# A change to a kernel

A Trainium2 kernel in Tile. Each change is traced through the code before it is run; then its result is given, and at the end why.

## The inputs

From the reference program:

~~~python
D_MODEL = 1024
BATCH = 1
SEQ = 512
DEPTH = 1
HEAD_DIM = 64
N_HEADS_FOX = 8
N_HEADS_MOBA = 8
FOX_WIDTH = N_HEADS_FOX * HEAD_DIM
MOBA_WIDTH = N_HEADS_MOBA * HEAD_DIM
MIX_WIDTH = FOX_WIDTH + MOBA_WIDTH
IN_WIDTH = 3 * FOX_WIDTH + 3 * MOBA_WIDTH + N_HEADS_FOX
Q_BLOCK = 128
MOBA_BLOCK = 256
MOBA_TOPK = 3
MOBA_Q_CHUNK = 64
NUM_BUCKETS = 32
MAX_DISTANCE = 128
N_EXPERTS = 32
TOP_K = 4
D_EXPERT = D_MODEL
SWIGLU_LIMIT = 7.0
SWIGLU_ALPHA = 1.702
EXPERT_ROW_BLOCK = 128
RMS_EPS = 1e-6
kernel_name = "hybrid_fox_moba_moe_block"
_drawn_inputs = setup_inputs
def setup_inputs(seed: int = 0) -> dict:
    key = jax.random.key(seed)
    ks = jax.random.split(key, 20)
    nrm = jax.random.normal
    f32 = jnp.float32
    return {
        "x": nrm(ks[0], (BATCH, SEQ, D_MODEL), f32),
        "c": nrm(ks[1], (BATCH, D_MODEL), f32),
        "w_ada": nrm(ks[2], (DEPTH, D_MODEL, 6 * D_MODEL), f32) * (0.5 * D_MODEL ** -0.5),
        "b_ada": nrm(ks[3], (DEPTH, 6 * D_MODEL), f32) * 0.01,
        "g_pre_mix": 1.0 + 0.05 * nrm(ks[4], (DEPTH, D_MODEL), f32),
        "g_post_mix": 1.0 + 0.05 * nrm(ks[5], (DEPTH, D_MODEL), f32),
        "w_in": nrm(ks[6], (DEPTH, D_MODEL, IN_WIDTH), f32) * D_MODEL ** -0.5,
        "b_forget": nrm(ks[7], (DEPTH, N_HEADS_FOX), f32) * 0.1,
        "rel_bias": nrm(ks[8], (NUM_BUCKETS, N_HEADS_MOBA), f32) * 0.5,
        "w_out": nrm(ks[9], (DEPTH, MIX_WIDTH, D_MODEL), f32) * MIX_WIDTH ** -0.5,
        "g_pre_ffn": 1.0 + 0.05 * nrm(ks[10], (DEPTH, D_MODEL), f32),
        "g_post_ffn": 1.0 + 0.05 * nrm(ks[11], (DEPTH, D_MODEL), f32),
        "w_router": nrm(ks[12], (DEPTH, D_MODEL, N_EXPERTS), f32) * D_MODEL ** -0.5,
        "b_router": nrm(ks[13], (DEPTH, N_EXPERTS), f32) * 0.01,
        "w_gate_up": nrm(ks[14], (DEPTH, N_EXPERTS, D_MODEL, 2 * D_EXPERT), f32) * D_MODEL ** -0.5,
        "b_gate_up": nrm(ks[15], (DEPTH, N_EXPERTS, 2 * D_EXPERT), f32) * 0.01,
        "w_down": nrm(ks[16], (DEPTH, N_EXPERTS, D_EXPERT, D_MODEL), f32) * D_EXPERT ** -0.5,
        "b_down": nrm(ks[17], (DEPTH, N_EXPERTS, D_MODEL), f32) * 0.01,
    }
def setup_inputs(seed=0):
    import zlib
    import numpy as np
    out = dict(_drawn_inputs(seed))
    spreads = {}
    factors = {'g_post_ffn': 3.962, 'b_router': 2.857, 'b_gate_up': 8.0, 'b_down': 8.0}
    for name, (base, spread) in spreads.items():
        noise = np.random.default_rng([zlib.crc32(name.encode()), seed]).standard_normal(out[name].shape)
        drawn = base * np.exp(spread * noise) if base else spread * noise
        out[name] = jnp.asarray(drawn.astype(out[name].dtype))
    for name, factor in factors.items():
        out[name] = (out[name] * factor).astype(out[name].dtype)
    return out
~~~

## The kernel

This version passes the check below. Parts that the changes do not touch are left out, as marked.

~~~python
import math
from contextlib import ExitStack
import numpy as np
import concourse.bacc as bacc
import concourse.bass as bass
import concourse.tile as tile
from concourse import mybir
from concourse.bass_utils import run_bass_kernel_spmd
F32 = mybir.dt.float32
F32R = mybir.dt.float32r
BF = mybir.dt.bfloat16
I32 = mybir.dt.int32
AF = mybir.ActivationFunctionType
OP = mybir.AluOpType
PSUM = bass.MemoryType.PSUM
S, D, NE = 512, 1024, 32
# ... lines 17 to 20 left out
RANK = [0] * NE
for _r, _p in enumerate(sorted(range(1, NE), key=lambda p: -CAP[p])):
    RANK[_p] = _r + 1
# ... lines 24 to 31 stand in the diff
    def __init__(self, nc):
        self.nc = nc
        self.pools = []
        self.srcs, self.tiles, self.where = [], {}, {}
# ... lines 36 to 38 left out
    def add(self, src, view):
        self.srcs.append((src, view))
        return len(self.srcs) - 1
# ... lines 42 to 48 left out
    def issue(self, most=1 << 30, eng=None):
        end = min(len(self.srcs), self.limit, self.issued + most)
        while self.issued < end:
# ... lines 52 to 60 left out
            self.tiles[self.issued] = v
            self.where[self.issued] = p
            self.issued += 1
    def take_in(self, i, tile, src):
        self.tiles[i] = tile
        self.nc.sync.dma_start(tile, src)
        self.where[i] = [None, 1, "", 1, True]
    def release(self, i, issue=True):
        self.where.pop(i)[3] -= 1
        del self.tiles[i]
        if issue:
            self.issue()
def kview(k):
    return lambda t: t.rearrange("p (k c) -> p k c", k=k)
def build(tc, io, dbg=None):
    nc = tc.nc
    with ExitStack() as ctx:
# ... lines 78 to 82 left out
        W = Loader(nc)
        W.add_pool(ring, 5, "raw")
        def wk(w, k0, nk, c0, ncol):
            return w[k0 * 128:(k0 + nk) * 128, c0:c0 + ncol].rearrange("(k p) c -> p k c", p=128)
        SH_M, SC_M, GT_M, SH_F, SC_F, GT_F = range(6)
        ada_ids, v_ids, qk_ids, wo_ids = {}, {}, {}, {}
        def add_ada(ch, half, kk):
            ada_ids[ch, half, kk] = W.add(wk(w_ada, 4 * kk, 4, ch * 1024 + half * 512, 512), kview(4))
        def add_v(g, half):
            v_ids[g, half] = W.add(wk(w_in, 4 * half, 4, 1024 + 1536 * g, 512), kview(4))
        def add_qk(q2, j):
            c0 = (0 if q2 < 2 else 1536) + 256 * (q2 % 2) + 512 * j
            qk_ids[q2, j] = W.add(wk(w_in, 0, 8, c0, 256), kview(8))
        def add_wo(k):
            wo_ids[k] = W.add(wk(w_out, 2 * k, 2, 0, 1024), kview(2))
        for q in range(4):
            for ch in (SC_M, SH_M):
                ada_ids[ch, q] = W.add(wk(w_ada, 0, 8, ch * 1024 + q * 256, 256), kview(8))
# ... lines 101 to 113 left out
                add_ada(ch, half, j)
        for k in range(4):
            add_wo(k)
# ... lines 117 to 130 stand in the diff
        def lazy_src(p, o):
            def src():
                if p not in sp_reg:
                    sp_reg[p] = expert_reg(p, mybir.EngineType.SP)
# ... lines 135 to 151 stand in the diff
        wsp = ph1.enter_context(tc.tile_pool(name="wsp", bufs=3))
        big = ph1.enter_context(tc.tile_pool(name="big", bufs=3))
        tri = big.tile([128, 512], F32, name="tri", tag="big", padded_shape=[128, 4096])
# ... lines 155 to 182 left out
        def rstd(ss, r):
# ... lines 184 to 186 left out
            nc.gpsimd.tensor_tensor(r, t, mh[:m].to_broadcast([m, n]), op=OP.pow)
# ... lines 188 to 193 left out
        selxd = tc.dram_tile([XSLOTS, NE], F32, name="selxd")
# ... lines 195 to 207 left out
        def mac_step(n=1):
            for _ in range(n):
                if not macs:
                    return
                ch, half, k = macs.pop(0)
                i = ada_ids[ch, half, k // 4]
                c = cond[:, k:k + 1]
                if k == 0:
                    mac[0] = long1.tile([128, 512], F32, name="acc", tag="acc", bufs=2)
                    nc.vector.tensor_scalar(mac[0], W.tiles[i][:, 0], c, None, op0=OP.mult)
                else:
                    nc.vector.scalar_tensor_tensor(mac[0], W.tiles[i][:, k % 4], c, mac[0], op0=OP.mult, op1=OP.add)
# ... lines 220 to 223 left out
        def ada_cols(psp, tag, bufs):
            while pend:
                ch, half, acc = pend.pop(0)
# ... lines 227 to 231 left out
        def split(raw, hi, lo, lo_eng=None):
            nc.scalar.activation(hi, raw, AF.Copy)
            (lo_eng or nc.gpsimd).tensor_tensor(lo, raw, hi.bitcast(F32), op=OP.subtract)
        wsplit = {}
        def qk_split(p, j):
            raw = W.tiles[qk_ids[p // 2, j]][:, :, 128 * (p % 2):128 * (p % 2) + 128]
            hi = wsp.tile([128, 8, 128], F32R, name="whi", tag="whi")
            lo = wsp.tile([128, 8, 128], F32R, name="wlo", tag="wlo")
            split(raw, hi, lo)
            if p % 2:
                W.release(qk_ids[p // 2, j])
            wsplit[p, j] = hi, lo
        with ExitStack() as st:
# ... lines 245 to 259 left out
            nc.sync.dma_start(bf_b, io["b_forget"].to_broadcast([128, 8]))
# ... lines 261 to 263 left out
            nc.sync.dma_start(br, io["b_router"].to_broadcast([128, 32]))
# ... lines 265 to 271 left out
            nc.scalar.activation(e, colT[:, 80:88], AF.Exp, scale=-1.0)
# ... lines 273 to 279 left out
            xT = big.tile([128, 8, 512], F32, name="xT", tag="big")
            junk = xT[:, 6:8].rearrange("p a b -> p (a b)")
            for t in range(4):
                nc.scalar.activation(junk, x_sb[:, t], AF.Square, accum_out=ss[:, t:t + 1])
                rstd(ss[:, t:t + 1], rs[:, t:t + 1])
                if t:
                    nc.scalar.activation(x_sb[:, t - 1], x_sb[:, t - 1], AF.Copy, scale=rs[:, t - 1:t])
            nc.scalar.activation(x_sb[:, 3], x_sb[:, 3], AF.Copy, scale=rs[:, 3:4])
            def x_transpose(k):
# ... lines 289 to 291 left out
                nc.scalar.activation(xT[:, k], px, AF.Copy)
            NPE = {SC_M: 3, SH_M: 2}
            aq, todo_q = {}, [(q, ch, k) for q in range(4) for ch in (SC_M, SH_M) for k in range(8 - NPE[ch])]
            def ada_macs(n):
                for _ in range(n):
                    q, ch, k = todo_q.pop(0)
                    if k == 0:
                        aq[q, ch] = xp.tile([128, 256], F32, name="accq", tag="accq", bufs=4)
                    a, w, c = aq[q, ch], W.tiles[ada_ids[ch, q]], cond[:, k:k + 1]
# ... lines 301 to 306 left out
            def ada_pool(q, ch):
                if not NPE[ch]:
                    return
                w = W.tiles[ada_ids[ch, q]]
                X = [128, 256]
                ts = xp.tile([128, 2, 256], F32, name="accp", tag="accp", bufs=2)
                for k in range(8 - NPE[ch], 8):
                    t = ts[:, k % 2]
                    nc.gpsimd.tensor_tensor(t, w[:, k], cond[:, k:k + 1].to_broadcast(X), op=OP.mult)
# ... lines 316 to 319 left out
            def ada_sums(q):
                ps = {}
                for ch in (SC_M, SH_M):
                    a = aq.pop((q, ch))
                    p = ps[ch] = ps1.tile([128, 2], F32, name="adaq", tag="adac", bufs=2)
                    parts = [aq.pop((q, ch, 1)), a] if NPE[ch] else [a]
# ... lines 326 to 345 left out
            def v_split(g, k, eng):
# ... lines 347 to 349 left out
                hi, lo = vsp[g, k // 2]
# ... lines 351 to 353 left out
            def v_mm(g, k):
                hi, lo = vsp[g, k // 2]
# ... lines 356 to 475 left out
        with ExitStack() as st:
# ... lines 477 to 481 left out
            def qk_proj(p, j):
                hi, lo = wsplit.pop((p, j))
# ... lines 484 to 612 left out
            def wo_split(k):
                if k < 3:
                    hi = wsp.tile([128, 1024], F32R, name="whi", tag="whi")
                    lo = wsp.tile([128, 1024], F32R, name="wlo", tag="wlo")
                elif k < 7:
                    if k == 3:
                        WO["t"] = long1.tile([128, 4, 2, 1024], F32R, name="hT", tag="hT")
                    hi, lo = WO["t"][:, k - 3, 0], WO["t"][:, k - 3, 1]
                else:
                    w = WO["w"]
                    hi, lo = w[:, 0:1024], w[:, 1024:2048]
# ... lines 624 to 633 left out
            def wo_mm(t, k, cs=(0, 1)):
# ... lines 635 to 637 left out
                hi, lo = WO[k]
# ... lines 639 to 670 left out
            for h in range(16):
# ... lines 672 to 703 left out
                if h == 10:
# ... lines 705 to 709 left out
                    nc.gpsimd.tensor_tensor(sw, wr, rowc[:, 2, :, None].to_broadcast([128, 8, 32]), op=OP.mult)
                    nc.vector.tensor_reduce(cst, sw.rearrange("p k e -> p e k"), axis=mybir.AxisListType.X, op=OP.add)
                if h == 11:
                    rows_out(0, 3, "T", 2)
                    pcs = ps2.tile([128, 32], F32, name="pcs", tag="T", bufs=2)
                    nc.tensor.matmul(pcs, ones.to_broadcast([128, 128]), cst, start=True, stop=True)
                    nc.vector.tensor_tensor(cst, pcs, br, op=OP.add)
                    nc.vector.tensor_tensor(wr, wr, rowc[:, 1, :, None].to_broadcast([128, 8, 32]), op=OP.mult)
# ... lines 718 to 730 left out
                if h == 3:
                    for t in range(5):
                        nc.sync.dma_start(accd[128 * t:128 * t + 128].rearrange("p (a b) -> p a b", b=128),
                                          zeros[:, None, :].to_broadcast([128, 8, 128]))
# ... lines 735 to 739 left out
        post = ctx.enter_context(tc.tile_pool(name="post", bufs=1, side="right", reuse_waits="tile"))
# ... lines 741 to 752 left out
        for b_ in range(1, NE + 1):
            if b_ == NE or CAP[b_] != CAP[a_] or RANK[b_] - b_ != RANK[a_] - a_:
# ... lines 755 to 770 left out
        nc.vector.tensor_copy(RT[:, :, :, 1], scol[:, 2:3, None].to_broadcast([128, 32, 4]))
# ... lines 772 to 779 left out
        oh = post.tile([128, 4, 4, 32], F32, name="oh")
        ag = post.tile([128, 4, 32], F32, name="ag")
# ... lines 782 to 784 left out
        with ExitStack() as st:
            pt_ = st.enter_context(tc.tile_pool(name="pt", bufs=1, side="right", reuse_waits="tile"))
# ... lines 787 to 789 left out
            def row_load(a):
                nc.sync.dma_start(rowb[:, a], rowd[a:a + 1].to_broadcast([128, 1024]))
            H = [slice(0, 512), slice(512, 1024)]
            xh = [long1.tile([128, 512], F32, name="acc", tag="acc", bufs=2) for _ in range(2)]
            rawt = pt_.tile([128, 2048], F32, name="rawt")
            xh = [rawt[:, H[0]], rawt[:, H[1]], pt_.tile([128, 512], F32, name="xh"), *xh]
# ... lines 796 to 808 left out
            def squares_x(t, c):
# ... lines 810 to 812 left out
                nc.vector.tensor_tensor_reduce(out=jb, in0=xt, in1=x, scale=1.0, scalar=0.0, op0=OP.mult, op1=OP.add,
                                               accum_out=ss[:, 2 + c:3 + c])
            def post_norm(t):
# ... lines 816 to 823 left out
                del SS[t], pso[t]
                xt = XP[:, t % 2]
                for c in range(2):
# ... lines 827 to 833 stand in the diff
                nc.vector.tensor_tensor(ss[:, 8:11], v[:, :, 0], v[:, :, 1], op=OP.add)
                nc.vector.tensor_scalar(ss[:, 8:9], ss[:, 8:9], 2.0, None, op0=OP.mult)
# ... lines 836 to 846 left out
            def norm_h(t):
# ... lines 848 to 853 left out
                if t < 2:
                    nc.scalar.activation(h2, xt, AF.Copy, scale=r[:, 1:2])
# ... lines 856 to 861 left out
            def post_T(t):
                xt, r = NR[t]
                hT2 = XP[:, 3].rearrange("p (k c) -> p k c", c=128)
                for c in range(2):
# ... lines 866 to 869 left out
                    nc.scalar.activation(hT2[:, 4 * c:4 * c + 4].rearrange("p a b -> p (a b)"), pt, AF.Copy)
# ... lines 871 to 878 left out
            def route_a(t):
                pl, r = pls.pop(t)
# ... lines 881 to 885 left out
                nc.vector.tensor_tensor(oh[:, t], iotaf[:, None, :32].to_broadcast([128, 4, 32]),
                                        i8[:, :4, None].to_broadcast([128, 4, 32]), op=OP.is_equal)
                with nc.allow_low_precision(reason="sums of 0s and one 1"):
                    nc.vector.tensor_reduce(At[:, t], oh[:, t].rearrange("p k e -> p e k"), axis=mybir.AxisListType.X,
# ... lines 890 to 896 left out
            def gate_exp():
                nc.vector.tensor_tensor(ge4, m8[:, :, 0:4], m8[:, :, 0:1].to_broadcast([128, 4, 4]), op=OP.subtract)
                nc.scalar.activation(ge4, ge4, AF.Exp)
            def gates():
                nc.vector.tensor_reduce(m8[:, :, 0], ge4, axis=mybir.AxisListType.X, op=OP.add)
                nc.vector.reciprocal(m8[:, :, 0], m8[:, :, 0])
                nc.vector.tensor_tensor(ge4, ge4, m8[:, :, 0:1].to_broadcast([128, 4, 4]), op=OP.mult)
                nc.vector.tensor_tensor(oh, oh, ge4[:, :, :, None].to_broadcast([128, 4, 4, 32]), op=OP.mult)
                nc.vector.tensor_reduce(ag, oh.rearrange("p t k e -> p t e k"), axis=mybir.AxisListType.X, op=OP.add)
                for j in range(3):
                    R = RT[:, :, :, 3 + j].rearrange("p e t -> p t e")
                    nc.vector.tensor_copy(R, ag)
                    if j < 2:
                        nc.vector.tensor_tensor(ag, ag, R, op=OP.subtract)
# ... lines 911 to 918 left out
            W.limit = moe_ids[1, 0]
# ... lines 920 to 957 left out
            mo1 = ctx.enter_context(tc.tile_pool(name="mo1", bufs=1, reuse_waits="tile"))
            bt = mo1.tile([96, 3072], BF, name="bt")
            nc.scalar.dma_start(bt, btd)
            xg = [mo1.tile([128, 1024], F32, name=f"xg{i}") for i in range(2)]
            nc.gpsimd.memset(xg[0], 0.0)
            def hi_lo(raw, rounded=True):
                hi = mo1.tile([128, 2048], F32R, name="mhi", tag="whi", bufs=4)
                lo = mo1.tile([128, 2048], F32R, name="mlo", tag="wlo", bufs=4)
                if rounded:
                    nc.scalar.activation(hi, raw, AF.Copy)
                return hi, lo
            def lo_part(eng, raw, hi, lo, a, b):
                eng.tensor_tensor(lo[:, a:b], raw[:, a:b], hi[:, a:b].bitcast(F32), op=OP.subtract)
            def first_raw(n):
                return W.tiles[moe_ids[0, n]].rearrange("p k c -> p (k c)")
# ... lines 973 to 975 left out
            W.release(moe_ids[0, 0], False)
# ... lines 977 to 989 left out
        mo = ctx.enter_context(tc.tile_pool(name="mo", bufs=2, reuse_waits="tile"))
        pm = ctx.enter_context(tc.tile_pool(name="pm", bufs=1, space=PSUM, reuse_waits="tile"))
        class Block:
            def __init__(self, weights, sel, tiles, whole=False):
                self.weights, self.sel, self.tiles, self.w = weights, sel, tiles, {}
                self.whole = whole
        class Tokens:
            def __init__(self, pos, R, slots, m=128, second=False, last=False, down="dn", whole=False):
                self.pos, self.R, self.slots, self.ps, self.a = pos, R, slots, {}, {}
                self.n, self.m, self.second = slots.shape[1], m, second
                self.side, self.last, self.down = self.n <= 64, last, "gu" if second else down
                self.whole = whole
        def stage_p(T, cols=slice(0, 6)):
            T.P = mo.tile([128, 4, 128], BF, name="P", tag="P")[:, :, :T.n]
            X = [128, 4, T.n]
            nc.vector.tensor_tensor(T.P, T.slots[:, None, :].to_broadcast(X), T.pos.to_broadcast(X), op=OP.is_equal)
            T.Rc = tokens_cols(T, cols)
        def tokens_cols(T, cols):
            R = mo.tile([128, 4, 6], BF, name="R", tag="R")
# ... lines 1009 to 1011 left out
        def slot_sums(T, R):
            n = R.shape[2]
            pr = pm.tile([128, 6], F32, name="pr", tag="tr", bufs=2)[:T.n, :n]
            for t in range(4):
                nc.tensor.matmul(pr, T.P[:, t], R[:, t], start=(t == 0), stop=(t == 3))
            sr = mo.tile([128, 6], F32, name="sr", tag="sr")[:T.n, :n]
            nc.vector.tensor_copy(sr, pr)
            return sr
        def stage_r(T, x):
            sr = slot_sums(T, T.Rc)
            T.g = mo.tile([128, 2], F32, name="g", tag="g", bufs=6)[:T.n]
            T.idx = mo.tile([128, 1], I32, name="idx", tag="idx", bufs=6)[:T.n]
# ... lines 1024 to 1034 left out
        def to_T(src, hi, lo):
            n, c = src.shape
            pt = pm.tile([128, 512], F32, name="ptr", tag="tr", bufs=2)
            pt = pt.rearrange("p (k n) -> p k n", n=n)[:, :c // 128]
            for k in range(c // 128):
                nc.tensor.transpose(pt[:, k], src[:, 128 * k:128 * k + 128], identf[:n, :n])
            nc.scalar.activation(hi, pt, AF.Copy)
            if lo is not None:
                nc.vector.tensor_tensor(lo, pt, hi.bitcast(F32), op=OP.subtract)
        class Parts:
            def __init__(self, t, n):
                self.side, self.whole = n <= 64, False
# ... lines 1047 to 1050 left out
            def halves(self, ks):
                return self.t[:, 0, ks], self.t[:, 1, ks]
            def mm(self, ps, kt, hi, lo, stop, start=False):
                if self.side:
                    x = self.both[:, kt]
                    p = [(x, hi), (x, lo)]
                else:
                    x, y = self.t[:, 0, kt], self.t[:, 1, kt]
                    p = [(x, hi), (x, lo), (y, hi)]
                for i, (x, w) in enumerate(p):
                    nc.tensor.matmul(ps, x, w, start=start and i == 0, stop=stop and i == len(p) - 1)
        class Whole:
            def __init__(self, t, n):
                self.whole = True
                self.t = t.rearrange("p a b -> p (a b)")[:, :8 * n].rearrange("p (k n) -> p k n", n=n)
            def halves(self, ks):
                return self.t[:, ks], None
            def mm(self, ps, kt, w):
                a = 64 * (kt % 2)
                nc.tensor.matmul(ps[a:a + 64], self.t[:, kt], w, start=kt < 2, stop=kt > 5)
        def parts_T(T, c, bufs):
            if T.whole:
                tag, X = (c + "Tn", [128, 16, 64]) if T.last and c == "a" else (c + "Tm", [128, 16, 128])
                return Whole(mo.tile(X, F32, name=c + "T", tag=tag, bufs=1 if tag == "aTn" else bufs), T.n)
            half = T.second or T.last and c == "a"
            X = [128, 16, 64 if half else 128]
            tag, bufs = (c + "Tn", 1) if half else (c + "Tm", bufs)
            return Parts(mo.tile(X, F32R, name=c + "T", tag=tag, bufs=bufs), T.n)
        def stage_x(T):
            T.xT = parts_T(T, "x", 2)
            m = 4 if T.n > 64 else 8
            for k in range(0, 8, m):
                to_T(T.x[:, 128 * k:128 * (k + m)], *T.xT.halves(slice(k, k + m)))
        def w_split(B, n):
            if B.whole:
                return
            raw, free = B.weights(n)
# ... lines 1088 to 1175 stand in the diff
        def position(p):
            def weights(n):
                i = moe_ids[p, n]
                return W.tiles[i].rearrange("p k c -> p (k c)"), lambda: W.release(i)
            return Block(weights, selb[:, p:p + 1], [], HALF[p])
        def tokens(p):
            e = expert_reg(p, mybir.EngineType.DVE) if p else 0
            es = bass.ds(e, 1) if p else slice(0, 1)
            pos = posT[:, es].rearrange("p a t -> p t a")
            R = RT[:, es].rearrange("p a t c -> p (a t) c")
            return [Tokens(pos, R, slot1[:, i:i + (64 if CAP[p] - i <= 64 else 128)], min(CAP[p] - i, 128), i > 0,
                           p == NE - 1, whole=HALF[p]) for i in range(0, CAP[p], 128)]
        def last_cols():
            T = blocks[NE - 1].tiles[0]
            for a in range(0, 128, 64):
                nc.vector.tensor_copy(last[a:a + T.m], T.g[:T.m, 0:1])
            p = T.pos[:, :, 0]
            nc.vector.tensor_scalar(keep, p, 0.0, None, op0=OP.is_equal)
            nc.vector.scalar_tensor_tensor(keep, p, float(T.m), keep, op0=OP.is_gt, op1=OP.add)
# ... lines 1195 to 1201 stand in the diff
            nc.vector.tensor_tensor(nx[:, 0:1], ncol[:, 0:1], nx[:, 0:1], op=OP.subtract)
            nc.vector.tensor_scalar(nx[:, 1:2], nx[:, 0:1], 0.0, None, op0=OP.is_gt)
            nc.vector.scalar_tensor_tensor(nx[:, 2:3], nx[:, 0:1], 128.0, nx[:, 1:2], op0=OP.is_gt, op1=OP.add)
            nc.vector.scalar_tensor_tensor(nx[:, 3:4], nx[:, 0:1], 256.0, nx[:, 2:3], op0=OP.is_gt, op1=OP.add)
            nc.vector.scalar_tensor_tensor(xb[:, 0:1], nx[:, 0:1], 384.0, nx[:, 3:4], op0=OP.is_gt, op1=OP.add)
            yield
            px = pm.tile([32, 3, 32], F32, name="px2", tag="tr", bufs=2)
# ... lines 1209 to 1215 stand in the diff
            jc = scol[0:32, 2:3]
            nc.vector.scalar_tensor_tensor(w, px[:, 2], 1.0 / 128, xs[:, 0], op0=OP.mult, op1=OP.subtract)
            nc.vector.tensor_scalar(w, w, jc, 128.0, op0=OP.add, op1=OP.mult)
            sel = mo.tile([32, 32], F32, name="selx", bufs=1)
            nc.vector.tensor_scalar(sel, xs[:, 0], jc, None, op0=OP.is_le)
            nc.vector.scalar_tensor_tensor(sel, xs[:, 1], jc, sel, op0=OP.is_gt, op1=OP.mult)
            nc.gpsimd.dma_start(selxd, sel)
            xv = mo.tile([32, 2], F32, name="xv", bufs=1)
            nc.vector.tensor_tensor(w, w, sel, op=OP.mult)
            nc.vector.tensor_reduce(xv[:, 0:1], w, axis=mybir.AxisListType.X, op=OP.add)
            nc.gpsimd.dma_start(m128d, xv[:, 0:1])
            nc.vector.tensor_tensor(w, iotaf[0:32], sel, op=OP.mult)
# ... lines 1228 to 1230 left out
            pe_ = pm.tile([1, 32], F32, name="pe", tag="tr", bufs=2)
# ... lines 1232 to 1234 left out
        blocks = [position(p) for p in range(NE)]
        last = mo.tile([128, 5], F32, name="last", bufs=1)
        last, keep = last[:, 0:1], last[:, 1:5]
        def prepare(p):
            blocks[p].tiles = tokens(p)
            for T in blocks[p].tiles:
                stage_p(T, slice(0, 6 if p else 3))
        def fetch(p):
            for T in blocks[p].tiles:
                x = xg[p % 2]
                if T.second:
                    x = mo.tile([128, 1024], F32, name="x2nd", tag="aTn", bufs=1)
# ... lines 1247 to 1253 stand in the diff
            nc.vector.tensor_scalar(less, key, ncol[:, 1:2], None, op0=OP.is_lt)
            pk = pm.tile([32, 1], F32, name="pk", tag="tr", bufs=2)
            nc.tensor.matmul(pk, less, onesb[:32, 0:1], start=True, stop=True)
            nc.vector.tensor_copy(ncol[:, 1:2], pk)
            nc.vector.tensor_scalar(onehot, rankr, ncol[:, 1:2], None, op0=OP.is_equal)
        def order():
            pk = pm.tile([96, 32], F32, name="pk", tag="tr", bufs=2)
            nc.tensor.matmul(pk, ecol.to_broadcast([32, 96]), onehot, start=True, stop=True)
# ... lines 1262 to 1265 left out
        def after(p, n, f, *a):
            later.setdefault((p, n), []).append((f, a))
        def each(f, p, *a):
            for T in blocks[p].tiles:
                f(T, *a)
        def parts(p, n, f, *a):
            at = seq.index((p, n))
            for k in range(3):
                def run(k=k):
                    for T in blocks[p].tiles:
                        for m in [k] if T.side and (p, n) != (NE - 2, 11) else [range(3), (), ()][k]:
                            f(T, *a, m)
                after(*seq[at + k], run)
        after(NE - 2, 8, last_cols)
# ... lines 1280 to 1293 stand in the diff
        split_to = 2
        prepare(0)
        fetch(0)
        W.issue(eng=nc.gpsimd)
        nc.vector.tensor_scalar(selb[:, 0:1], scol[0:96, 3:4], 0.0, None, op0=OP.is_equal)
        pc_ = pm.tile([32, 32], F32, name="pcnt", tag="tr", bufs=2)
# ... lines 1300 to 1302 left out
        pn = pm.tile([32, 1], F32, name="pn", tag="tr", bufs=2)
# ... lines 1304 to 1308 left out
        for n in (1, 2):
            lo_part(nc.vector, first_raw(n), *first[n], 0, LO_V)
            lo_part(nc.gpsimd, first_raw(n), *first[n], LO_V, 2048)
            W.release(moe_ids[0, n])
        nc.gpsimd.memset(xg[1], 0.0)
# ... lines 1314 to 1320 stand in the diff
            if i == 0:
                order()
                W.limit = len(W.srcs)
# ... lines 1324 to 1339 stand in the diff
            if i in (16, 18, 22):
                next(further)
        gt = W.take(W.slot())[:, 0:1024]
        nc.sync.dma_start(gt, rowd[3:4].to_broadcast([128, 1024]))
        nreg = nc.values_load(nxt, min_val=0, max_val=XSLOTS - 1)
        with tc.For_i(0, nreg, 1) as xj:
            xe = nc.values_load(eid[0:1, bass.ds(xj, 1)], engines=(mybir.EngineType.SP,), min_val=0, max_val=NE - 1)
            row = selxd[bass.ds(xj, 1)]
            sb = mo.tile([128, 33], F32, name="sb", bufs=1)
            nc.sync.dma_start(sb[:, 0:32], row.to_broadcast([128, 32]))
            nc.sync.dma_start(sb[:, 32:33], m128d[bass.ds(xj, 1)].to_broadcast([128, 1]))
            sc = mo.tile([96, 1], F32, name="sc", bufs=1)
            for i in range(3):
                nc.sync.dma_start(sc[32 * i:32 * i + 32], row.rearrange("a b -> b a"))
            scr = mo.tile([96, 1], BF, name="scr", bufs=1)
            nc.vector.tensor_copy(scr, sc)
            sb4 = sb[:, 0:32, None].to_broadcast([128, 32, 4])
            px = mo.tile([128, 1, 4], F32, name="px", bufs=1)
            Rx = mo.tile([128, 4, 6], BF, name="Rx", bufs=1)
# ... lines 1359 to 1365 stand in the diff
                    nc.vector.tensor_copy(Rx[:, :, 2 + i], rx)
                else:
# ... lines 1368 to 1374 stand in the diff
            stage_p(T)
            stage_r(T, xg[0])
            for n in range(2):
                w_split(B, n)
            stage_x(T)
            for n in range(12):
                if n + 2 < 12:
                    w_split(B, n + 2)
                w_mm(B, n)
# ... lines 1384 to 1390 stand in the diff
        acc = [acc[t // 2][:, t % 2] for t in range(4)]
        rows = slice(0, blocks[NE - 1].tiles[0].m)
        T = blocks[NE - 1].tiles[0]
# ... lines 1394 to 1409 left out
        B = blocks[NE - 1]
        for f in END:
            f, n = f[0], int(f[1:])
            if f == "m":
                w_mm(B, n)
                for g, a in later.get((NE - 1, n), ()):
                    g(*a)
            elif f == "q":
                stats(n)
            elif f == "o":
                scaled(n)
# ... lines 1421 to 1427 stand in the diff
                elif f == "b":
                    nc.vector.scalar_tensor_tensor(z[rows, h], ps[rows], last[rows], z[rows, h], op0=OP.mult, op1=OP.add)
                elif f == "c":
# ... lines 1431 to 1439 left out
_SHAPES = {
    "x": (S, D), "rows": (88, 128), "w_ada": (D, 6 * D), "w_in": (D, 3080), "b_forget": (1, 8), "rel_bias": (32, 8),
    "w_out": (D, D), "w_router": (D, NE), "b_router": (1, NE), "w_gate_up": (NE, D, 2 * D), "w_down": (NE, D, D),
    "b_moe": (NE, 3 * D), "onehot": (33, 640),
# ... lines 1444 to 1470 left out
~~~

## The check

Each version is built for the chip and then run in the instruction-level simulator with its race detector on. The run must end, and the outputs must be finite and agree with the reference within bounds. A version can fail by a data race, a semaphore race, a deadlock, NaN or inf, wrong values, a read of memory that it has not written, or a refusal by the build. The simulator fills memory that was never written with NaN and refuses most reads of bytes that still belong to an earlier tile. Tile gives a tile its slot at its first write; tiles of one tag take their slots in the order in which the code first writes them, while other ready work may be reordered; a deadlock over slots is found when the kernel is built. The race detector takes semaphore waits and drains, with what follows from them, as order. Queue order serves between TensorE's matmuls and transposes, except in the row-tile case below; on another engine it does not order a compute instruction's write after an earlier compute instruction's read, whatever the distance. It also counts as data races, when nothing orders them, two engines on one PSUM bank and 32-partition quadrant, reads included; two matmuls from different row tiles of one tiling mode into one bank and quadrant; and two Pool instructions in which different Q7 cores both read or both write the same 16 partitions, the cores being counted from each operand's start partition. A wait on an engine's compute instruction covers its earlier compute instructions. Most reads of SBUF or PSUM bytes last written under another tensor's name are refused, padding included.

## Change 1, to the kernel above

~~~diff
--- before.py
+++ after.py
@@ -24,8 +24,6 @@
 HALF = [c <= 64 for c in CAP]
 LAST = 2
 END = 'm10 m11 q0 q1 o0 q2 o1 b1 q3 o2 b0 a0 o3 a1 c0 c1 z0'.split()
-LASTN = 9
-HK = {"e1": (31,8), "a0": 4, "a1": 2, "x": 9, "f": 1, "p": 5}
 C7 = 7.0 / (1.0 + math.exp(-1.702 * 7.0))
 NEG = -1e30
 class Loader:
@@ -117,14 +115,12 @@
             if k < 2:
                 add_ada(GT_F, 1, k)
         wg, wd = io["w_gate_up"], io["w_down"]
-        ORDER = [(j, kk, h) for j in range(2) for kk in range(2) for h in range(2)] + [(2, kk, 0) for kk in range(4)]
+        ORDER = [(q, kk) for q in range(3) for kk in range(4)]
         def expert_src(e, o):
-            j, kk, h = o
+            q, kk = o
             es = slice(e, e + 1) if isinstance(e, int) else bass.ds(e, 1)
-            if j < 2:
-                c = 1024 * h + 512 * j
-                return wg[es, 512 * kk:512 * kk + 512, c:c + 512].rearrange("a (k p) c -> p (a k) c", p=128)
-            return wd[es, 256 * kk:256 * kk + 256, :].rearrange("a (k p) c -> p (a k) c", p=128)
+            w, c = (wg, 1024 * q) if q < 2 else (wd, 0)
+            return w[es, 256 * kk:256 * kk + 256, c:c + 1024].rearrange("a (k p) c -> p (a k) c", p=128)
         def expert_reg(p, eng):
             return nc.values_load(perm[0:1, p:p + 1], engines=(eng,), min_val=0, max_val=NE - 1)
         sp_reg = {}
@@ -135,17 +131,16 @@
                 return expert_src(sp_reg[p], o)
             return src
         moe_ids = {}
-        seq = [(0, n) for n in range(12)] + [(1, n) for n in range(8)]
-        for p in range(2, NE):
-            n = 4 if p < NE - 1 else 8
-            seq += [(p, m) for m in range(n)] + [(p - 1, m) for m in range(8, 12)] + [(p, m) for m in range(n, 8)]
+        seq = [(0, n) for n in range(8)]
+        for p in range(1, NE):
+            seq += [(p, n) for n in range(8)] + [(p - 1, n) for n in range(8, 12)]
         seq += [(NE - 1, n) for n in range(8, 12)]
         for p, n in seq:
             o = ORDER[n]
             if p + n == 0:
                 moe_ids[0, 0] = -1
             else:
-                moe_ids[p, n] = W.add(lazy_src(p, o) if p else expert_src(0, o), kview(4 if o[0] < 2 else 2))
+                moe_ids[p, n] = W.add(lazy_src(p, o) if p else expert_src(0, o), kview(2))
         W.limit = moe_ids[0, 3]
         ph1 = ctx.enter_context(ExitStack())
         long1 = ph1.enter_context(tc.tile_pool(name="long1", bufs=1))
@@ -827,7 +822,7 @@
                     nc.vector.scalar_tensor_tensor(xt[:, H[c]], xt[:, H[c]], r[:, 0:1], xr.pop((t, c)), op0=OP.mult,
                                                    op1=OP.add)
                 if t == 0:
-                    W.take_in(moe_ids[0, 0], kview(4)(rawt), expert_src(0, ORDER[0]))
+                    W.take_in(moe_ids[0, 0], kview(2)(rawt), expert_src(0, ORDER[0]))
                 for n in ((), (5, 6), (7,), ())[t]:
                     x_load(n // 2, n % 2)
                 v = ss[:, 2:8].rearrange("p (a b) -> p a b", b=2)
@@ -1088,88 +1083,63 @@
             B.w[n] = hi_lo(raw)
             lo_part(nc.vector, raw, *B.w[n], 0, 2048)
             free()
-        def gu_bank(T, tag="gu"):
-            return pm.tile([128, 512], F32, name="gu", tag=tag, bufs=4 if tag == "gu" else 2)
-        def whole_mm(B, n):
-            j, kk, h = ORDER[n]
-            raw, free = B.weights(n)
-            T, = B.tiles
-            sel = B.sel.to_broadcast([96, T.n])
-            x, nk, nc_ = (T.xT, 4, 1) if j < 2 else (T.aT, 2, 2)
-            for c in range(nc_):
+        def banks(tag):
+            return pm.tile([128, 1024], F32, name="gu", tag=tag, bufs=2 if tag == "gu" else 1)
+        def w_mm(B, n):
+            q, kk = ORDER[n]
+            if B.whole:
+                raw, free = B.weights(n)
+            else:
+                hi, lo = B.w.pop(n)
+            for T in B.tiles:
                 if kk == 0:
-                    T.ps[j, c if j == 2 else h] = gu_bank(T, "gu" if j < 2 else T.down)
-                ps = T.ps[j, c if j == 2 else h]
-                o = 1024 * h + 512 * j if j < 2 else 2048 + 512 * c
-                for k in range(nk):
-                    a = 512 * k if j < 2 else 1024 * k + 512 * c
-                    x.mm(ps, nk * kk + k, raw[:, a:a + 512])
-                    if nk * kk + k == 1:
-                        nc.tensor.matmul(ps[:64], sel, bt[:, o:o + 512], start=False, stop=False)
-            free()
-        def w_mm(B, n):
-            if B.whole:
-                return whole_mm(B, n)
-            j, kk, h = ORDER[n]
-            hi, lo = B.w.pop(n)
-            for T in B.tiles:
+                    T.ps[q] = banks("gu" if q < 2 else T.down)
+                x = T.xT if q < 2 else T.aT
                 sel = B.sel.to_broadcast([96, T.n])
                 m = slice(0, 2 * T.n if T.side else T.n)
-                if j < 2:
-                    if kk == 0:
-                        T.ps[j, h] = gu_bank(T)
-                    ps = T.ps[j, h]
-                    for k in range(4):
-                        kt = 4 * kk + k
-                        cs = slice(512 * k, 512 * k + 512)
-                        T.xT.mm(ps[m], kt, hi[:, cs], lo[:, cs], kt == 7, kt == 0)
-                        if kt == 0:
-                            c = 1024 * h + 512 * j
-                            nc.tensor.matmul(ps[:T.n], sel, bt[:, c:c + 512], start=False, stop=False)
-                else:
-                    if kk == 0:
-                        for c in range(2):
-                            T.ps[2, c] = gu_bank(T, T.down)
-                    for k in range(2):
-                        kt = 2 * kk + k
-                        for c in range(2):
-                            cs = slice(1024 * k + 512 * c, 1024 * k + 512 * c + 512)
-                            T.aT.mm(T.ps[2, c][m], kt, hi[:, cs], lo[:, cs], kt == 7, kt == 0)
-                            if kt == 0:
-                                o = 2048 + 512 * c
-                                nc.tensor.matmul(T.ps[2, c][:T.n], sel, bt[:, o:o + 512], start=False, stop=False)
-        def summed(T, key, t, part):
+                for k, c in [(k, c) for c in range(2) for k in range(2)]:
+                    ps, kt = T.ps[q][:, 512 * c:512 * c + 512], 2 * kk + k
+                    cs = slice(1024 * k + 512 * c, 1024 * k + 512 * c + 512)
+                    if B.whole:
+                        x.mm(ps, kt, raw[:, cs])
+                    else:
+                        x.mm(ps[m], kt, hi[:, cs], lo[:, cs], kt == 7, kt == 0)
+                    if kt == 1:
+                        o = 1024 * q + 512 * c
+                        nc.tensor.matmul(ps[:T.n], sel, bt[:, o:o + 512], start=False, stop=False)
+            if B.whole:
+                free()
+        def summed(T, q, t, part):
             if not T.side:
-                return T.ps.pop(key)[:T.n] if part == 2 else None
+                return T.ps.pop(q)[:T.n] if part == 2 else None
             if part == 0:
-                nc.scalar.activation(t, T.ps[key][T.n:2 * T.n], AF.Copy)
+                nc.scalar.activation(t, T.ps[q][T.n:2 * T.n], AF.Copy)
             elif part == 1:
-                nc.vector.tensor_tensor(t, T.ps.pop(key)[:T.n], t, op=OP.add)
+                nc.vector.tensor_tensor(t, T.ps.pop(q)[:T.n], t, op=OP.add)
             return t
-        def swiglu(T, j, part):
+        def swiglu(T, q, part):
             if part == 0:
-                T.gl = [mo.tile([128, 512], F32, name=n, tag=n, bufs=1)[:T.n] for n in ("ge", "li")]
-            ge, li = T.gl
-            g = summed(T, (j, 0), ge, part)
-            l = summed(T, (j, 1), li, part)
-            if part == 2:
-                nc.scalar.activation(ge, g, AF.Gelu_apprx_sigmoid)
-                nc.vector.tensor_scalar(li, l, -6.0, 8.0, op0=OP.max, op1=OP.min)
-                T.a[j] = mo.tile([128, 512], F32, name="a", tag="a")[:T.n]
-                nc.vector.scalar_tensor_tensor(T.a[j], ge, C7, li, op0=OP.min, op1=OP.mult)
-        def act_T(T, j):
-            if j == 0:
-                T.aT = parts_T(T, "a", 1)
-            to_T(T.a.pop(j), *T.aT.halves(slice(4 * j, 4 * j + 4)))
+                T.a[q] = mo.tile([128, 1024], F32, name=("ge", "li")[q], tag=("ge", "li")[q], bufs=2 - q)[:T.n]
+            t = T.a[q]
+            v = summed(T, q, t, part)
+            if part < 2:
+                return
+            if q == 0:
+                nc.scalar.activation(t, v, AF.Gelu_apprx_sigmoid)
+            else:
+                nc.vector.tensor_scalar(t, v, -6.0, 8.0, op0=OP.max, op1=OP.min)
+                nc.vector.scalar_tensor_tensor(T.a[0], T.a[0], C7, T.a.pop(1), op0=OP.min, op1=OP.mult)
+        def act_T(T):
+            T.aT = parts_T(T, "a", 1)
+            a, m = T.a.pop(0), 4 if T.n > 64 else 8
+            for k in range(0, 8, m):
+                to_T(a[:, 128 * k:128 * (k + m)], *T.aT.halves(slice(k, k + m)))
         def finish(T, part):
             if part == 0:
-                T.y = mo.tile([128, 1024], F32, name="y", tag="aTn" if T.second else "y", bufs=1)[:T.n]
-            for c in range(2):
-                yc = T.y[:, 512 * c:512 * c + 512]
-                y = summed(T, (2, c), yc, part)
-                if part == 2:
-                    nc.scalar.activation(yc, y, AF.Copy, scale=T.g[:, 0:1])
+                T.y = mo.tile([128, 1024], F32, name="y", tag="aTn" if T.second else "li", bufs=1)[:T.n]
+            y = summed(T, 2, T.y, part)
             if part == 2:
+                nc.scalar.activation(T.y, y, AF.Copy, scale=T.g[:, 0:1])
                 idx = bass.IndirectOffsetOnAxis(ap=T.idx[:T.m, :1], axis=0)
                 nc.gpsimd.indirect_dma_start(out=accd, out_offset=idx, in_=T.y[:T.m], in_offset=None, bounds_check=S + 127, oob_is_err=True,
                                              compute_op=OP.add)
@@ -1195,7 +1165,7 @@
         def further_blocks():
             nx = mo.tile([32, 4], F32, name="nx", bufs=1)
             xb = mo.tile([32, 2], BF, name="xb", bufs=1)
-            w = mo.tile([32, 32], F32, name="xw", tag="ge", bufs=1)
+            w = oh[0:32, 0, 0]
             nc.vector.tensor_tensor(w, onehot, capr, op=OP.mult)
             nc.vector.tensor_reduce(nx[:, 0:1], w, axis=mybir.AxisListType.X, op=OP.add)
             nc.vector.tensor_copy(xb[:, 1:2], nx[:, 0:1])
@@ -1209,7 +1179,7 @@
             nc.tensor.matmul(px[:, 0], xb[:, 0:1].to_broadcast([32, 32]), strictb[:32, :32], start=True, stop=True)
             nc.tensor.matmul(px[:, 1], xb[:, 0:1].to_broadcast([32, 32]), identb[:32, :32], start=True, stop=True)
             nc.tensor.matmul(px[:, 2], xb[:, 1:2].to_broadcast([32, 32]), identb[:32, :32], start=True, stop=True)
-            xs = mo.tile([32, 2, 32], F32, name="xs", tag="a")
+            xs = ag[0:32, 0:2]
             nc.vector.tensor_copy(xs[:, 0], px[:, 0])
             nc.vector.tensor_tensor(xs[:, 1], xs[:, 0], px[:, 1], op=OP.add)
             nc.vector.tensor_copy(nxt, xs[0:1, 1, 31:32])
@@ -1247,7 +1217,7 @@
                     nc.gpsimd.memset(x[:T.n], 0.0)
                 stage_r(T, x)
         def order_rank():
-            key = mo.tile([32, 32], F32, name="key", tag="ge", bufs=1)
+            key = mo.tile([32, 32], F32, name="key", tag="ge", bufs=2)
             nc.vector.scalar_tensor_tensor(key, cnt, 32.0, keyb[:, 0:32], op0=OP.mult, op1=OP.add)
             nc.vector.scalar_tensor_tensor(ncol[:, 1:2], ncol[:, 0:1], 32.0, keyb[:, 32:33], op0=OP.mult, op1=OP.add)
             less = mo.tile([32, 32], BF, name="less", tag="li", bufs=1)
@@ -1280,14 +1250,13 @@
         for p in range(NE):
             parts(p, 3, swiglu, 0)
             parts(p, 7, swiglu, 1)
-            after(p, (HK["a0"] if p < NE - 1 else 6) if p > 1 else 5, each, act_T, p, 0)
-            after(*((p + 1, HK["a1"]) if 0 < p < NE - 1 else HK["e1"] if p else (p, 8)), each, act_T, p, 1)
+            after(*((p + 1, 1) if p + 1 < NE else (p - 1, 11)), each, act_T, p)
             if p + 1 < NE:
-                after(*((p - 1, HK["x"]) if p > 1 else (p, 10 - 7 * p)), each, stage_x, p + 1)
+                after(p, 5 if p else 6, each, stage_x, p + 1)
             if p and p + 2 < NE:
-                after(p, HK["f"], fetch, p + 2)
+                after(p, 1, fetch, p + 2)
             if p + 3 < NE:
-                after(p, HK["p"] if p else 11, prepare, p + 3)
+                after(p, 5 if p else 6, prepare, p + 3)
             if p + 1 < NE:
                 parts(p, 11, finish)
         AHEAD = 3
@@ -1314,7 +1283,7 @@
         blocks[0].w = first
         stage_x(blocks[0].tiles[0])
         for i, (p, n) in enumerate(seq[:-LAST]):
-            while split_to < min(i + (AHEAD if i < len(seq) - LASTN else 1), len(seq) - LAST - 1):
+            while split_to < min(i + AHEAD, len(seq) - LAST - 1):
                 split_to += 1
                 w_split(blocks[seq[split_to][0]], seq[split_to][1])
             w_mm(blocks[p], n)
@@ -1324,16 +1293,15 @@
                 W.issue()
             if i == 1:
                 gates()
-            if i == 4:
                 prepare(1)
-            if i == 8:
+            if i == 2:
+                fetch(1)
+            if i == 3:
                 T = blocks[0].tiles[0]
                 gate(T, slot_sums(T, tokens_cols(T, slice(3, 6))))
+            if i == 4:
+                prepare(2)
             if i == 5:
-                fetch(1)
-            if i == 9:
-                prepare(2)
-            if i == 10:
                 fetch(2)
             for f, a in later.get((p, n), ()):
                 f(*a)
@@ -1359,7 +1327,7 @@
             rx = mo.tile([128, 4], F32, name="rx", bufs=1)
             nc.vector.tensor_copy(Rx[:, :, 0:3], RT[:, 0, :, 0:3])
             for i, v in enumerate((posT, *(RT[:, :, :, 3 + i] for i in range(3)))):
-                w3 = mo.tile([128, 32, 4], F32, name="w3", tag="a")
+                w3 = mo.tile([128, 32, 4], F32, name="w3", tag="li", bufs=1)
                 nc.vector.tensor_tensor(w3, v, sb4, op=OP.mult)
                 nc.vector.tensor_reduce(rx, w3.rearrange("p e t -> p t e"), axis=mybir.AxisListType.X, op=OP.add)
                 if i:
@@ -1368,7 +1336,7 @@
                     nc.vector.tensor_scalar(px[:, 0], rx, sb[:, 32:33], None, op0=OP.subtract)
             def xw(n):
                 t = mo1.tile([128, 2048], F32, name="xraw", tag="whi", bufs=4)
-                nc.sync.dma_start(kview(4 if n < 8 else 2)(t), expert_src(xe, ORDER[n]))
+                nc.sync.dma_start(kview(2)(t), expert_src(xe, ORDER[n]))
                 return t, lambda: None
             T = Tokens(px.rearrange("p a t -> p t a"), Rx, slot1[:, 0:128], down="gu")
             B = Block(xw, scr, [T])
@@ -1384,7 +1352,8 @@
                 if n == 3 or n == 7:
                     for m in range(3):
                         swiglu(T, n // 4, m)
-                    act_T(T, n // 4)
+                if n == 7:
+                    act_T(T)
             for m in range(3):
                 finish(T, m)
         acc = [W.take(W.slot()).rearrange("p (a b) -> p a b", a=2) for _ in range(2)]
@@ -1421,7 +1390,7 @@
             elif f in "abc":
                 c = n
                 h = slice(512 * c, 512 * c + 512)
-                ps = T.ps[2, c]
+                ps = T.ps[2][:, h]
                 up = slice(T.n, T.n + T.m)
                 if f == "a":
                     nc.scalar.activation(zy[rows, h], ps[up], AF.Copy, scale=last[up])
~~~

### Trace

1. The diff in order.
- `LASTN`, `HK` are deleted.
- `ORDER` becomes 12 `(q, kk)` chunks, and `expert_src` takes 256 rows by 1024 columns.
- `seq` becomes (0,0..7), then (p,0..7),(p-1,8..11); `moe_ids` and `take_in` use `kview(2)`.
- `banks` makes [128,1024] PSUM tiles: `gu` bufs 2, `dn` bufs 1.
- `w_mm` absorbs `whole_mm`. `summed`, `swiglu`, `act_T` and `finish` work on 1024 columns, with tags `ge` (2) and `li` (1, also `y`).
- `further_blocks` puts `w` in `oh` and `xs` in `ag`; `key` gets bufs 2.
- Hooks move; lookahead is always `AHEAD`; prepare, fetch and gate happen at i = 1 to 5.
- Further loop: `w3` uses `li`, `kview(2)`, one `act_T` after n = 7. The end reads `T.ps[2][:, h]`.

2. Weight indices. n=0 is q=0, kk=0: rows 0..255, gate columns 0..1023. n=5 is q=1, kk=1: rows 256..511, columns 1024..2047. n=11 is q=2, kk=3: `wd` rows 768..1023. The destination view is [128,2,1024], equal to the source's "p (a k) c". In `w_mm`, `cs` = 1024k+512c picks row tile kt = 2kk+k, columns 512c. Bias offset `1024 * q + 512 * c` gives 0, 1024, 2048, the former gate, up, down layout of `bt`. These agree.

3. Are the PSUM groups sound? Each c is 512 fp32, one bank. Non-whole: kt=0 starts, kt=1 adds, then bias with `start=False`, and kt=7 stops. Whole: kt=0 starts partitions 0..63 and kt=1 starts 64..127; bias enters `ps[:T.n]`, with T.n = 64, after both. The Trainium skill's PSUM page states that a `first_mm` clears its own bank on the quadrants written, so kt=1 does not clear the lower half. The order has c outer and k inner, so kt=0 precedes kt=1 in each bank. Closed.

4. PSUM room: `gu` 2×2 banks, `dn` 2, `tr` 2, total 8 of 8. The tile is one read operand over two banks; the skill's advanced page says one instruction may read several PSUM banks.

5. SBUF in `mo`: formerly `ge` 2, `li` 2, `a` 4, `y` 4 KiB, together 12. Now `ge` 2×4 and `li` 4, together 12. No growth.

6. Does `gu` with two slots deadlock? One tile: q0 at (p,0) and q1 at (p,4) fill both; q0's last read is at the latest after (p,5), before (p+1,0). With two tiles and a side second, T2's q1 at (p,4) needs T2's q0, whose part 1 add is emitted after that `w_mm`. The add needs only the ACT copy from part 0 and q0's bank, not q1, so it is ready work that may go ahead. No cycle. A second tile's down tile in `gu` at (p,8) finds p+1's q0 already consumed.

7. `dn` with one slot: taken at (p,8); its finish parts come after (p,11), (p+2,0), (p+2,1), all before (p+1,8). For p=30 all parts run at (30,11), ahead of (31,8).

8. `li` with one slot: `li` is taken after (p,7) and its part 2 comes at the latest after (p-1,9). For p=0 that is (1,1), where `parts` was registered before `act_T`, so the value is complete when transposed. `y` of p-1 starts at (p-1,11), ending by (p+1,1), before the next `li` at (p+1,7). Two tiles: T1 goes through all parts before T2's part 0. `ge`: held (p,3) to (p+1,1), while p+1 starts at (p+1,3); two tiles still fit.

9. `aTm` with one slot: written after (p+1,1), read to (p,11), which precedes (p+2,0); next write (p+2,1). The last position writes its `aTn` tile after (30,11), before (31,8).

10. `aTn` shared by `x2nd`, second `aT`, second `y`. At (p+1,1) `act_T(p)` was registered in iteration p, `fetch(p+3)` in p+1, so `aT` precedes `x2nd`. The old hooks gave (p,4) and then (p+1,1): the same order. `x2nd(p+2)` at (p,1) precedes `aT(p)` in both versions. Its `stage_x(p+2)` at (p+1,5) does not read `aT(p)`. Which positions exceed 128 is in left-out lines; no printed line shows a new cycle.

11. `P` and `R`, two slots each. `prepare(0)`, `prepare(1)` at i=1; `fetch(1)` at i=2 reads P(1); the gate sums at i=3 read P(0) last; `prepare(2)` at i=4 follows; `fetch(2)` at i=5; `prepare(3)` after (0,6). Would a two-tile position 1 block on P(0)? Its second `pr` would precede the gate's `pr` in tag `tr`, a cycle. The old order, prepare at 4, fetch at 5, gate at 8, is identical in sequence, and that kernel built, so position 1 has one tile.

12. Data before use: `order()` at i=0 sets `perm` and raises the limit before lazy sources issue. `gates()` precedes `prepare(1)` at i=1, so RT columns 3..5 exist. `stage_x(1)` after (0,6) follows `fetch(1)`. `fetch(3)` at (1,1) overwrites `xg[1]` after that `stage_x(1)`. `fetch(p+2)` at (p,1) follows `stage_x(p)` at (p-1,5).

13. Loader: at i=5 the split reaches seq[8] = (1,0). Raws 3..7 were freed by the splits at i=0..4, and each release issues. Hi/lo: chunks i to i+3 fill four buffers. At the tail lookahead stops at (31,9). (31,10) and (31,11) were not split by the printed loop before either, which fits a whole last position.

14. `oh[0:32, 0, 0]` is [32,32] and `ag[0:32, 0:2]` is [32,2,32], both fp32 SBUF. Their printed last use is `gates()` at i=1; the generator starts at i=16 and writes `w` and `xs` under those names before reading. VectorE gets one PSUM input beside `xs`. Closed.

15. `to_T` for n=64 writes 8×64 = 512 columns, for n=128 4×128: one bank each way. Further loop: `w3` is 2 KiB in `li`, released each trip; `swiglu` parts 0..2 at n=3 and 7, then `act_T`. In the end code, bank c of `T.ps[2]` holds the same half as the former `T.ps[2, c]`; Tile serializes the engines per bank.

16. Forecast: no certain fault was found. The riskiest new access is T2's q1 write into the two-slot `gu` at (p,4), closed by the independence of `nc.vector.tensor_tensor(t, T.ps.pop(q)[:T.n], t, op=OP.add)`. The residue is a slot deadlock that hinges on the unseen capacities. A pass is expected.

Verdict before the run: it passes the check (chance of passing: 77 in 100).

### Result

The version passed the check. It also gave the right result on a Trainium2 chip.

## Why change 1 passed

A near version read memory that it had not written, or went out of bounds:

~~~text
RuntimeError: Attempt to read data for sbuf tensor RT_2728 (id: 303) accessed memory that's potentially conflicting with
  - yp_2595 (line 597, 
~~~

From that version to this one:

~~~diff
--- before.py
+++ after.py
@@ -1293,8 +1293,8 @@
                 W.issue()
             if i == 1:
+                gates()
                 prepare(1)
             if i == 2:
                 fetch(1)
-                gates()
             if i == 3:
                 T = blocks[0].tiles[0]
~~~

The easiest break was the moved `prepare(1)`, formerly at `i == 4` and now at `i == 1`. It calls `stage_p(T, slice(0, 6 if p else 3))`, so position 1 asks `tokens_cols` for all six columns of `RT`. In the printed code, columns 3 to 5 are written only in `gates()`, by `nc.vector.tensor_copy(R, ag)` with `R = RT[:, :, :, 3 + j]`. The line that keeps this right is `gates()` ahead of `prepare(1)` within `if i == 1:`. Position 0 may prepare earlier because it takes only columns 0 to 2; its gate columns are read at `i == 3` by `slice(3, 6)`.

The near version ran `prepare(1)` at `i == 1` and `gates()` at `i == 2`, after `fetch(1)`. Its message is a refused read of `RT_2728` over bytes conflicting with `yp_2595`. The reading instruction is not named. Likely it is the column copy in `tokens_cols`, whose body is left out. The printed difference is only the place of `gates()`.

The rule comes from the check and the message: most reads of bytes last written under another tensor's name are refused. Tile can order a read after a write only if the code issues the write first. The near version on a chip: not run.

The trace in hindsight. The forecast was right. Step 12 decided it: "gates() precedes `prepare(1)` at i=1, so RT columns 3..5 exist" is the relation that the near version breaks. One figure is false: step 15 puts `w3` at 2 KiB, but [128, 32, 4] in F32 is 32 × 4 × 4 = 512 bytes per partition. It fits the 4 KiB `li` slot either way, so the conclusion stands. The recount agrees: 8 PSUM banks, 12 KiB before and after for the listed tags, and `seq[8]` = (1,0) at i=5.

Steps 10 and 11 rested on unseen capacities, step 11 by inferring one tile for position 1 from a kernel that built. Step 13 guessed that the last position is whole. The pass settles the open doubt in step 16, a slot deadlock, for this build. It does not show which positions have two tiles.

To carry over. When a change moves a consumer earlier in a software schedule, list each column it reads and check that the call writing those columns still comes before it in the code, because Tile orders a read only after writes already issued.
